# A change to a kernel

A Trainium2 kernel in Tile. Each change is traced through the code before it is run; then its result is given, and at the end why.

## The inputs

From the reference program:

~~~python
D_MODEL = 1024
BATCH = 1
SEQ = 512
DEPTH = 2
N_HEADS = 16
HEAD_DIM = D_MODEL // N_HEADS
D_FF = -(-8 * D_MODEL // (3 * 256)) * 256
N_A_LAYERS = DEPTH // 2
N_B_LAYERS = DEPTH - N_A_LAYERS
BLOCK = 128
ROPE_THETA = 10000.0
NORM_EPS = 1e-6
DILATED_BRANCHES = ((128, 1), (512, 4), (2048, 16))
DEPTH_2 = 1
HG_HEADS = 4
HG_KDIM = 128
HG_VDIM = 128
HG_KWIDTH = HG_HEADS * HG_KDIM
HG_WIDTH = HG_HEADS * HG_VDIM
DA_HEADS = 4
DA_HEAD_DIM = 64
DA_WIDTH = DA_HEADS * 2 * DA_HEAD_DIM
MIX_WIDTH = HG_WIDTH + DA_WIDTH
IN_SIZES = (HG_KWIDTH, HG_KWIDTH, HG_WIDTH, HG_WIDTH, DA_WIDTH, DA_WIDTH, DA_WIDTH)
IN_WIDTH = sum(IN_SIZES)
D_FF_2 = -(-8 * D_MODEL // (3 * 256)) * 256
CHUNK = 64
Q_BLOCK = 128
EPS = 1e-6
N_MOD = 6
_drawn_inputs = setup_inputs
def setup_inputs(seed=0):
    out = dict(first_inputs(seed))
    for name, value in second_inputs(seed + 1).items():
        if name != "x":
            out[name + "_2"] = value
    return out
def setup_inputs(seed=0):
    import zlib
    import numpy as np
    out = dict(_drawn_inputs(seed))
    spreads = {}
    factors = {'norm_mix': 3.272,
     'norm_kv': 8.0,
     'norm_ffn': 2.922,
     'norm_final': 2.708,
     'b_ada_2': 4.443,
     'norm1_w_2': 7.539,
     'hgrn_gnorm_w_2': 8.0,
     'diff_lambda_k1_2': 4.634,
     'diff_lambda_q2_2': 64.0,
     'diff_lambda_k2_2': 64.0,
     'diff_subln_w_2': 64.0,
     'norm2_w_2': 8.0,
     'final_norm_w_2': 7.678}
    for name, (base, spread) in spreads.items():
        noise = np.random.default_rng([zlib.crc32(name.encode()), seed]).standard_normal(out[name].shape)
        drawn = base * np.exp(spread * noise) if base else spread * noise
        out[name] = __import__('jax').numpy.asarray(drawn.astype(out[name].dtype))
    for name, factor in factors.items():
        out[name] = (out[name] * factor).astype(out[name].dtype)
    return out
~~~

## The kernel

This version passes the check below. Parts that the changes do not touch are left out, as marked.

~~~python
import math
from contextlib import ExitStack
import numpy as np
import concourse.bass as bass
import concourse.tile as tile
from concourse import mybir
from concourse._compat import with_exitstack
FT = mybir.dt.float32
FR = mybir.dt.float32r
U8 = mybir.dt.uint8
I32 = mybir.dt.int32
AF = mybir.ActivationFunctionType
OP = mybir.AluOpType
P = 128
T = 512
D = 1024
KT = 8
NTB = 4
FF = 2816
NF = FF // P
HALF = NF // 2
EPS = 1e-6
NEG = -1.0e30
UNIT = 16
LATE = 2
ORDER2 = (0, 1, 2, 3, 4, 5, 6, 7)
LAT = 0.2
RAWBUFS = 2
QKBUFS = 2
VEC = {}
_o = 0
for _n, _w in (("norm_mix0", 8), ("norm_mix1", 8), ("norm_kv", 8), ("norm_ffn0", 8), ("norm_ffn1", 8),
               ("norm_final", 8), ("norm1", 8), ("norm2", 8), ("final", 8), ("c", 8), ("b_ada", 48),
               ("gnorm", 1), ("subln", 1), ("lb", 8), ("lam", 256)):
    VEC[_n] = (_o, _w)
    _o += _w
NVEC = _o
CST = {"tri": 0, "nones": 1, "mask0": 2, "ident": 3}
def weight_plan():
    tiles = []
    gains = {}
    def gain(name, width, i0):
        for hu in range(i0 // 8, len(tiles) // 8):
            gains[hu] = (name, width)
    def form_a(name, m_list, nk=KT, k0=0, c0=0):
        for m in m_list:
            for k in range(nk):
                tiles.append((name, (k0 + k) * P, c0 + m * P))
    def form_b(name, c0):
        for k in range(KT):
            for j in range(4):
                tiles.append((name, k * P, c0 + j * P))
    def pair_k(name, ca, cb):
        for k in range(KT):
            for c in (ca, cb):
                tiles.append((name, k * P, c))
    def out_proj(name, order):
        for ks in (order[:KT - LATE], order[KT - LATE:]):
            for m in range(KT):
                for k in ks:
                    tiles.append((name, k * P, m * P))
    def ffn(g, u, d):
        for half in range(2):
            for f in range(half * HALF, (half + 1) * HALF):
                form_a(g, [f])
                form_a(u, [f])
            form_a(d, range(8), nk=HALF, k0=half * HALF)
# ... lines 68 to 78 left out
    for p in range(8):
        i = len(tiles)
        pair_k("w_kv", p * P, D + p * P)
        gain("norm_kv", 256, i)
        if p % 2 == 0:
            i = len(tiles)
            pair_k("w_q_b", p * P, (p + 1) * P)
            gain("norm_mix1", 256, i)
    out_proj("w_o_b", range(KT))
    ffn("w_gate1", "w_up1", "w_down1")
# ... lines 89 to 101 left out
    ffn("w_ffn_gate_2", "w_ffn_up_2", "w_ffn_down_2")
    return tiles, gains
PLAN, GAINS = weight_plan()
NTILES = len(PLAN)
NUNITS = -(-NTILES // UNIT)
class Core:
    def __init__(self, nc):
        self.nc = nc
        self.pe_t = 0.0
        self.act_t = 0.0
        self.dve_t = 0.0
        self.flags = {}
        self.free = list(range(8))
        self.held = []
        self.threads = []
    def mm(self, out, lhsT, rhs, start, stop, n=512, group=True):
        self.nc.tensor.matmul(out, lhsT, rhs, start=start, stop=stop, skip_group_check=not group)
        self.pe_t += n / 2400.0 * (4 if rhs.dtype == FT else 1) + 0.003
    def tr(self, out, in_, ident):
        self.nc.tensor.transpose(out, in_, ident)
        self.pe_t += 0.11
    def act(self, out, in_, func, n=512, **kw):
        self.nc.scalar.activation(out, in_, func, **kw)
        extra = sum(0.09 for k in ("scale", "bias", "accum_out") if k in kw and not isinstance(kw[k], float))
        self.act_t = max(self.act_t, self.pe_t) + n / 1200.0 + 0.06 + extra
        return self.act_t + LAT
    def _dve(self, n, rate):
        self.dve_t = max(self.dve_t, self.pe_t) + n / rate + 0.07
        return self.dve_t + LAT
    def tt(self, out, a, b, op, n=512):
        self.nc.vector.tensor_tensor(out, a, b, op)
        return self._dve(n, 960.0)
    def ts(self, out, a, s1, s2, op0, op1=None, n=512, fast=True):
        if op1 is None:
            self.nc.vector.tensor_scalar(out, a, s1, None, op0)
        else:
            self.nc.vector.tensor_scalar(out, a, s1, s2, op0, op1)
        return self._dve(n, 1920.0 if fast else 960.0)
    def stt(self, out, a, s, b, op0, op1, n=512):
        self.nc.vector.scalar_tensor_tensor(out, a, s, b, op0, op1)
        return self._dve(n, 960.0)
    def now(self):
        return self.pe_t + LAT
    def set(self, flag, t=0.0):
        self.flags[flag] = t
    def get(self, *flags):
        for f in flags:
            if f not in self.flags:
                yield f
        t = max(self.flags[f] for f in flags)
        if t > self.pe_t:
            yield t
    def alloc(self, n=1):
        if len(self.free) < n:
            yield lambda: len(self.free) >= n
        got, self.free = self.free[:n], self.free[n:]
        return got
    def reserve(self, banks):
        self.held = [b for b in banks if b not in self.free]
        self.free = [b for b in self.free if b not in banks]
    def release(self, banks):
        self.free += [b for b in banks if b not in self.held]
        self.held = [b for b in self.held if b not in banks]
    def spawn(self, gen, prio=10):
        th = [prio, len(self.threads), gen, None, 0.0]
        self.threads.append(th)
    def run(self, main):
        self.spawn(main, 1000)
        live = self.threads
        while live:
            ready = []
            for th in live:
                c = th[3]
                if c is None or (c in self.flags if isinstance(c, str) else c()):
                    ready.append(th)
            assert ready, ([(th[0], th[3]) for th in live], self.free)
            now = [th for th in ready if th[4] <= self.pe_t]
            if now:
                th = min(now, key=lambda q: (q[0], q[1]))
            else:
                th = min(ready, key=lambda q: q[4])
                self.pe_t = th[4]
            th[3], th[4] = None, 0.0
            try:
                r = next(th[2])
            except StopIteration:
                live.remove(th)
                continue
            if isinstance(r, (int, float)):
                th[4] = r
            else:
                th[3] = r
@with_exitstack
def kernel_body(ctx: ExitStack, tc, wst, wada, xT, vec, cst, rope, bias1, alibi, hmask, out):
    nc = tc.nc
    E = Core(nc)
    ctx.enter_context(tc.manual_schedule())
    persist = ctx.enter_context(tc.tile_pool(name="persist", bufs=1))
    wpool = ctx.enter_context(tc.tile_pool(name="wpool", bufs=3))
    tmp = ctx.enter_context(tc.tile_pool(name="tmp", bufs=2))
    psum = ctx.enter_context(tc.tile_pool(name="psum", bufs=1, space=bass.MemoryType.PSUM))
    ps = psum.tile([P, 8, 512], FT, name="ps")
    h = persist.tile([P, KT, T], FT, name="h")
    xh = persist.tile([P, KT, T], FR, name="xh")
    xl = persist.tile([P, KT, T], FR, name="xl")
    vt = persist.tile([P, NVEC], FT, name="vt")
    ident = persist.tile([P, P], FT, name="ident")
    cr = persist.tile([P, 4, P], FR, name="cr")
    ones = persist.tile([P, 1], FT, name="ones")
    mod = persist.tile([P, 48], FT, name="mod")
    sc = persist.tile([P, KT], FT, name="sc")
    acc = persist.tile([P, T], FT, name="acc")
    acc2 = persist.tile([P, T], FT, name="acc2")
    rb = persist.tile([P, T], FT, name="rb")
    rc = persist.tile([P, 4, NTB], FT, name="rc")
    gv = persist.tile([P, 64], FT, name="gv")
    def V(name, k=0, n=1):
        o, _ = VEC[name]
        return vt[:, o + k:o + k + n]
    def C(name):
        return cr[:, CST[name], :]
    raw, half_hi, half_lo = {}, {}, {}
    state = {"loaded": 0, "prepped": 0, "i": 0}
    NHALF = -(-NTILES // 8)
    def load_unit(split=1):
        u = state["loaded"]
        t = wpool.tile([P, UNIT * P], FT, name="wraw", bufs=RAWBUFS)
        n = min(UNIT, NTILES - u * UNIT) * P
        s = n // split
        for i in range(split):
            nc.sync.dma_start(t[:, i * s:(i + 1) * s], wst[u, :, i * s:(i + 1) * s])
        raw[u] = t
        state["loaded"] += 1
    def prep_half(split=1):
# ... lines 236 to 240 left out
        hi = wpool.tile([P, 1024], FR, name="whi")
        lo = wpool.tile([P, 1024], FR, name="wlo")
# ... lines 243 to 249 left out
        else:
            name, w = g
            for i in range(n // w):
                k = PLAN[t0 + i * (w // P)][1] // P
                c = slice(i * w, (i + 1) * w)
                E.act(hi[:, c], src[:, c], AF.Copy, scale=V(name, k), n=w)
                E.stt(lo[:, c], src[:, c], V(name, k), hi[:, c].bitcast(FT), OP.mult, OP.subtract, n=w)
        half_hi[hu], half_lo[hu] = hi, lo
        state["prepped"] += 1
    def wtile(i, n=1, look=2, top=NHALF - 1):
        hu = i // 8
        while state["prepped"] <= min(hu + look, top):
            while state["loaded"] <= min(state["prepped"] // 2 + RAWBUFS - 1, NUNITS - 1):
                load_unit()
            prep_half()
        o = (i % 8) * P
        return half_hi[hu][:, o:o + n * P], half_lo[hu][:, o:o + n * P]
    def take(n):
        i = state["i"]
        state["i"] += n
        return i
    def skip_to_unit():
        state["i"] = -(-state["i"] // UNIT) * UNIT
    HALVES = (slice(0, T // 2), slice(T // 2, T))
    FULL = slice(0, T)
    def xs(k):
        return xh[:, k, :], xl[:, k, :]
    def mm3(o, w, x, first, last, n=T):
        E.mm(o, w[0], x[0], first, False, n=n)
        E.mm(o, w[0], x[1], False, False, n=n)
        E.mm(o, w[1], x[0], False, last, n=n)
    def gemm_a(bank, i0, x=xs, nk=KT, stride=1, look=2, top=NHALF - 1, cols=FULL, hook=None, need=None):
        n = cols.stop - cols.start
        for k in range(nk):
            if need:
                yield from E.get(f"{need}{k}")
            a, b = x(k)
            mm3(ps[:, bank, cols], wtile(i0 + k * stride, look=look, top=top), (a[:, cols], b[:, cols]), k == 0,
                k == nk - 1, n)
            if hook:
                hook(k)
            yield
    def gemm_two(banks, i0, hook=None, need=None, sk=1, sm=KT, halves=None):
        for t, cols in enumerate(halves or (FULL,)):
            for k in range(KT):
                if hook:
                    hook(k)
                if need:
                    yield from E.get(f"{need}{k}_{t}" if halves else f"{need}{k}")
                for y in range(2):
                    mm3(ps[:, banks[y], cols], wtile(i0 + sk * k + sm * y, look=2 - y if sm > 1 else 2),
                        (xh[:, k, cols], xl[:, k, cols]), k == 0, k == KT - 1, cols.stop - cols.start)
                yield
    def gemm_b(banks, i0, hook=None, need=None):
        for k in range(KT):
            if hook:
                hook(k)
            if need:
                yield from E.get(f"{need}{k}")
            wh, wl = wtile(i0 + 4 * k, 4)
            for tb in range(NTB):
                o = ps[:, banks[tb], :]
                a, b = xh[:, k, tb * P:(tb + 1) * P], xl[:, k, tb * P:(tb + 1) * P]
                E.mm(o, a, wh, k == 0, False)
                E.mm(o, a, wl, False, False)
                E.mm(o, b, wh, False, k == KT - 1)
                yield
    def split_hi(k, gain=None):
        if gain is None:
            return E.act(xh[:, k, :], h[:, k, :], AF.Copy)
        return E.act(xh[:, k, :], h[:, k, :], AF.Copy, scale=V(gain, k))
    def split_lo(k, gain=None):
        if gain is None:
            return E.tt(xl[:, k, :], h[:, k, :], xh[:, k, :].bitcast(FT), OP.subtract)
        return E.stt(xl[:, k, :], h[:, k, :], V(gain, k), xh[:, k, :].bitcast(FT), OP.mult, OP.subtract)
    def square(a, k, gain=None, c=FULL):
        q = tmp.tile([P, T], FT, name="sq") if k else a
        n = c.stop - c.start
        if gain is None:
            return q[:, c], E.act(q[:, c], h[:, k, c], AF.Square, n=n)
        return q[:, c], E.act(q[:, c], h[:, k, c], AF.Square, scale=V(gain, k), n=n)
    SPLIT = {"L2": KT - 2, "Z": KT - 2, "F2": 0}
    def update(m, bank, tag, x=True, gain=None, scale=None, gain2=None, after=None, t=None):
        c = FULL if t is None else HALVES[t]
        n = c.stop - c.start
        if scale is None:
            d = E.tt(h[:, m, c], ps[:, bank, c], h[:, m, c], OP.add, n=n)
        else:
            d = E.stt(h[:, m, c], ps[:, bank, c], scale(m), h[:, m, c], OP.mult, OP.add, n=n)
        E.release([bank])
        if tag is None:
            return
        yield d
        if x and after is None:
            d1 = split_hi(m, gain)
            yield d1
            d1 = split_lo(m, gain)
            E.set(f"{tag}x{m}", d1)
        if m:
            yield from E.get(f"{tag}a{m - 1}" + (f"_{t}" if t is not None and m > SPLIT[tag] else ""))
        q, d = square(acc, m, c=c)
        if gain2:
            q2, d2 = square(acc2, m, gain2, c)
        yield d
        if m:
            d = E.tt(acc[:, c], acc[:, c], q, OP.add, n=n)
        if gain2:
            yield d2
            if m:
                d = E.tt(acc2[:, c], acc2[:, c], q2, OP.add, n=n)
        E.set(f"{tag}a{m}" + ("" if t is None else f"_{t}"), d)
        if x and after is not None:
            yield from E.get(f"{after}{m}")
            d1 = split_hi(m, gain)
            yield d1
            d1 = split_lo(m, gain)
            E.set(f"{tag}x{m}", d1)
    ALL = tuple(range(NTB))
    BLOCKS = ((0, 1), (2, 3))
    def col_sums(src, bank, tbs=ALL, c0=0):
        for tb in tbs:
            E.mm(ps[:, bank, c0 + tb:c0 + tb + 1], src[:, tb * P:(tb + 1) * P], ones, True, True, n=16)
    def rsqrt_cols(dst, m, n=NTB):
        t = tmp.tile([P, 3, n], FT, name="rs")
        yield E.act(t[:, 0], m, AF.Ln, n=4)
        yield E.act(t[:, 1], t[:, 0], AF.Exp, scale=-0.5, n=4)
        E.tt(t[:, 2], t[:, 1], t[:, 1], OP.mult, n=4)
        E.tt(t[:, 2], t[:, 2], m, OP.mult, n=4)
        E.ts(t[:, 2], t[:, 2], -0.5, 1.5, OP.mult, OP.add, n=4)
        yield E.tt(dst, t[:, 1], t[:, 2], OP.mult, n=4)
    def rstd_cols(dst, src, bank, width, tbs=ALL):
        col_sums(src, bank, tbs)
        yield E.now()
        n = len(tbs)
        m = tmp.tile([P, n], FT, name="ms")
        yield E.ts(m, ps[:, bank, tbs[0]:tbs[0] + n], 1.0 / width, EPS, OP.mult, OP.add, n=4)
        yield from rsqrt_cols(dst, m, n)
    def bcast(src, bank, tbs=ALL):
        for i, tb in enumerate(tbs):
            E.tr(ps[:, bank, tb * P:(tb + 1) * P], src[:, i:i + 1].to_broadcast([P, P]), ident)
    def norm(tag, cols, banks=None, table=None, gate=None):
        yield from E.get(f"{tag}a{KT - 1}")
        if gate:
            yield from E.get(gate)
        b = banks or (yield from E.alloc())
        preload()
        yield from rstd_cols(rc[:, 0], acc, b[0], D)
        if table:
            preload(table)
        E.set(cols, E.pe_t)
        bcast(rc[:, 0], b[0])
        yield E.now()
        E.set(f"{tag}rb", E.act(rb, ps[:, b[0], :], AF.Copy))
        if banks is None:
            E.release(b)
    LNEXP = "natural_log_exp_and_others"
    SILU = "silu_and_others"
    table = {"now": None}
    def preload(name=LNEXP):
        nc.scalar.preload_act_table_set(name)
        E.act_t += 1.3
    KEYS = (((1, 0), (3, 384)), ((2, 0),), ((0, 0),))
    QRYS = (((2, 0), (0, 384)), ((1, 0),), ((3, 0),))
    GW = (512, 256, 512)
    KPOS = {j: (g, c0) for g, bl in enumerate(KEYS) for j, c0 in bl}
    ZB = (0, 2, 4)
    PASSES = ((0, 0), (0, 1), (1, 0))
    def out_proj(tag, o, flags, xfree, upd, order=tuple(range(KT)), scale=None, halves=None):
        def add_k(k):
            yield from E.get(flags[k])
            yield E.act(xh[:, k, :], o[:, k, :], AF.Copy)
            E.set(f"{tag}k{k}", E.tt(xl[:, k, :], o[:, k, :], xh[:, k, :].bitcast(FT), OP.subtract))
        def partial(m, b):
            yield E.now()
            if scale is None:
                E.tt(h[:, m, :], ps[:, b, :], h[:, m, :], OP.add)
            else:
                E.stt(h[:, m, :], ps[:, b, :], scale(m), h[:, m, :], OP.mult, OP.add)
            E.release([b])
        yield from E.get(xfree)
# ... lines 430 to 458 left out
    def ffn(tag, pool, explicit, upd, split=False):
        ph = [pool.tile([P, T], FR, name=f"ph{i}") for i in range(HALF)]
        pl = [pool.tile([P, T], FR, name=f"pl{i}") for i in range(HALF)]
        def act_chain(half, f, bg, bu):
            if half:
                yield from E.get(f"{tag}d{f}")
            s = pool.tile([P, T], FT, name="fs", bufs=2)
            if explicit:
                yield E.act(s, ps[:, bg, :], AF.Silu)
                d = E.tt(s, ps[:, bu, :], s, OP.mult)
            else:
                yield from E.get(f"{tag}rb")
                g = pool.tile([P, T], FT, name="fg", bufs=2)
                u = pool.tile([P, T], FT, name="fu", bufs=2)
                d = E.tt(g, ps[:, bg, :], rb, OP.mult)
                E.tt(u, ps[:, bu, :], rb, OP.mult)
                yield d
                yield E.act(s, g, AF.Silu)
                d = E.tt(s, s, u, OP.mult)
            E.release([bg, bu])
            yield d
            yield E.act(ph[f], s, AF.Copy)
            E.set(f"{tag}p{half}_{f}", E.tt(pl[f], s, ph[f].bitcast(FT), OP.subtract))
        for half in range(2):
            for f in range(HALF):
                bg, bu = yield from E.alloc(2)
                if half == 0 and f == 0:
                    yield from gemm_two((bg, bu), take(2 * KT), need=f"{tag}x", halves=HALVES if explicit else None)
                else:
                    yield from gemm_a(bg, take(KT))
                    yield from gemm_a(bu, take(KT))
                E.spawn(act_chain(half, f, bg, bu), 4)
            last = KT - 2 if half and split else KT
            for m in range(last):
                b = yield from E.alloc()
                hook = (lambda k: E.set(f"{tag}d{k}", E.now())) if m == KT - 1 else None
                yield from gemm_a(b[0], take(HALF), lambda k: (ph[k], pl[k]), nk=HALF,
                                  need=f"{tag}p{half}_" if m == 0 else None, hook=hook)
                E.spawn(upd(m, b[0], half), 3)
            if last == KT:
                continue
            i = take((KT - last) * HALF)
            for t in range(2):
                for m in range(last, KT):
                    b = yield from E.alloc()
                    yield from gemm_a(b[0], i + (m - last) * HALF, lambda k: (ph[k], pl[k]), nk=HALF, cols=HALVES[t],
                                      top=NHALF - 1 if t else (i + (KT - last) * HALF - 1) // 8)
                    E.spawn(upd(m, b[0], half, t), 3)
# ... lines 507 to 510 left out
    craw = tmp.tile([P, 4, P], FT, name="craw", tag="sq")
# ... lines 512 to 514 left out
    for k in range(3, KT):
        nc.sync.dma_start(h[:, k, :], xT[:, k, :])
    nc.vector.memset(ones, 1.0)
    preload()
    def make_vz(pool):
        vz = [pool.tile([P, NTB, 2, P], FR, name=f"vz{i}") for i in range(2)]
        for t in vz:
            nc.gpsimd.memset(t.bitcast(FT), 0.0)
        return vz
    def evac_v(tag, pool, p, bank, vz, keep=False):
        yield from E.get(f"{tag}0rb")
        f = pool.tile([P, T], FT, name="vT", bufs=2)
# ... lines 527 to 533 left out
        b = yield from E.alloc()
        for j in range(NTB):
            E.tr(ps[:, b[0], j * P:(j + 1) * P], f[:, j * P:(j + 1) * P], ident)
        yield E.now()
        z = ps[:, b[0], :].rearrange("p (j hd e) -> p j hd e", j=NTB, hd=2)
        hi = [vz[0][:, :, hd, hd * 64:(hd + 1) * 64] for hd in range(2)]
        for hd in range(2):
# ... lines 541 to 562 left out
    def attention0(pool):
        o = pool.tile([P, KT, T], FT, name="o")
        vz = make_vz(pool)
        qk = {}
        def evac_qk(p, which, bank, scale, keep=False):
            yield from E.get("A0rb")
            f = pool.tile([P, T], FT, name="qkf", bufs=2)
            d = E.stt(f, ps[:, bank, :], scale, rb, OP.mult, OP.mult)
            E.release([] if keep else [bank])
            if keep:
# ... lines 573 to 576 left out
            hi = pool.tile([P, T], FR, name=which + "hi", bufs=QKBUFS)
            lo = pool.tile([P, T], FR, name=which + "lo", bufs=QKBUFS)
# ... lines 579 to 581 left out
        def first_hook(k):
            if k == 0:
# ... lines 584 to 586 left out
                nc.scalar.activation(cr, craw, AF.Copy)
                nc.vector.tensor_copy(ident, craw[:, 3, :])
            if k + 2 < KT:
                split_hi(k + 2, "norm_mix0")
# ... lines 591 to 595 left out
        def pair(p):
# ... lines 597 to 599 left out
            def chain(g):
# ... lines 601 to 603 left out
                t = e[g] = pool.tile([P, 2, GW[g]], FT, name=f"e{g}")
                yield E.ts(t.bitcast(I32), z[g].bitcast(I32), 0x7FFFFFFF, None, OP.bitwise_and, n=n, fast=False)
                yield E.act(t, t, AF.Exp, scale=-1.0, n=n)
                yield E.act(t, t, AF.Ln, bias=1.0, n=n)
                yield E.stt(t, z[g], 0.0, t, OP.max, OP.add, n=n)
                if p:
                    yield from E.get(f"Asp{g}_{p - 1}")
                hi = pool.tile([P, 2, GW[g]], FR, name=f"sph{g}")
                lo = pool.tile([P, 2, GW[g]], FR, name=f"spl{g}")
# ... lines 613 to 615 left out
            def weights(g):
# ... lines 617 to 625 left out
                hi = pool.tile([P, 2, GW[g]], FR, name=("wh0", "wh1", "sph2")[g])
                lo = pool.tile([P, 2, GW[g]], FR, name=("wl0", "wl1", "spl2")[g])
# ... lines 628 to 632 left out
            def suffix(j):
                g, c0 = KPOS[j]
                for hd in range(2):
                    for j2 in range(3, j - 1, -1):
                        g2, c2 = KPOS[j2]
                        n = T - P * j2
                        for i in range(2):
                            E.mm(ps[:, ZB[g] + hd, c0 + P * (j2 - j):c0 + T - P * j],
                                 C("tri") if j2 == j else C("nones"), sp[g2][i][:, hd, c2:c2 + n],
                                 False, True, n=n, group=False)
# ... lines 643 to 676 left out
        for p in range(8):
            if p == 0:
# ... lines 679 to 682 left out
                E.spawn(pair(p), 10 + p)
            for which, scale in (("q", 0.125), ("k", 1.0))[:2 * (p > 0)]:
                if p >= QKBUFS:
                    yield from E.get(f"Aqk{p - QKBUFS}")
                early = (p, which) == (1, "q")
                b = (5,) if early else (yield from E.alloc())
                yield from gemm_a(b[0], take(KT))
                E.spawn(evac_qk(p, which, b[0], scale, early), 4)
                if which == "k":
                    E.spawn(pair(p), 10 + p)
# ... lines 693 to 698 left out
        yield from out_proj("O0", o, [f"Ao{k}" for k in range(KT)], "Ax",
                            lambda m, b, t: update(m, b, "F0", gain="norm_ffn0", after="O0r"))
    def ada(pool):
        tiles = []
        def load():
            i = len(tiles)
            if i < 6 * KT:
                wt = pool.tile([P, D], FT, name="adaw", bufs=4)
                nc.sync.dma_start(wt, wada[i // KT, i % KT])
                tiles.append(wt)
# ... lines 709 to 713 left out
        for j in range(6):
            a = pool.tile([P, D], FT, name="adacc", bufs=2)
# ... lines 716 to 727 left out
            row = pool.tile([1, D], FT, name="adar", bufs=2)
# ... lines 729 to 731 left out
            r8 = pool.tile([KT, P], FT, name="ada8", bufs=2)
# ... lines 733 to 741 left out
    def softmax_rows(s, g, banks, bias, mx, den):
        d = 0.0
        c = X0[g]
        for i, c0 in QRYS[g]:
            n = P * (i + 1)
            for hd in range(2):
                nc.vector.tensor_tensor_reduce(s[:, hd, c0:c0 + n], ps[:, banks[hd], c0:c0 + n], bias[:, T - n:],
                                               1.0, 2 * NEG, OP.add, OP.max, mx[:, c:c + 1])
                d = E._dve(n + 20, 960.0)
# ... lines 751 to 760 left out
        yield d
        nc.vector.reciprocal(den[:, cs], den[:, cs])
        yield E._dve(16, 960.0)
    def attention1(pool):
        o = pool.tile([P, KT, T], FT, name="o")
        vz = make_vz(pool)
        bias = pool.tile([P, T], FT, name="bias")
        rp = pool.tile([P, 2, T], FT, name="rp")
# ... lines 769 to 771 left out
        def evac_qk(p, which, bank, scale, x):
# ... lines 773 to 775 left out
            f = pool.tile([P, T], FT, name="rf", bufs=2)
            fs = pool.tile([P, T], FT, name="rfs", bufs=2)
            t1 = pool.tile([P, T], FT, name="rt", bufs=2)
            d = E.act(f, ps[:, bank, :], AF.Copy)
            for q4 in range(4):
                s4 = q4 ^ 1
                nc.sync.dma_start(fs[q4 * 32:(q4 + 1) * 32, :], f[s4 * 32:(s4 + 1) * 32, :])
            E.stt(t1, ps[:, bank, :], scale, rp[:, 0, :], OP.mult, OP.mult)
            E.release([bank])
            yield d + 2.4
            yield E.stt(fs, fs, scale, rp[:, 1, :], OP.mult, OP.mult)
            yield E.tt(t1, t1, fs, OP.add)
            if p >= 2:
                yield from E.get(f"Bqk{p - 2}")
            hi = pool.tile([P, T], FR, name=which + "hi", bufs=2)
            lo = pool.tile([P, T], FR, name=which + "lo", bufs=2)
# ... lines 792 to 796 left out
        def rope_scale():
            yield from E.get("B0rb")
            for i in range(2):
                d = E.tt(rp[:, i, :], rp[:, i, :], rb, OP.mult)
            E.set("Brope", d)
        def pair(p):
            last = p == 7
            mx = pool.tile([P, 8], FT, name="mx", bufs=2)
            den = pool.tile([P, 8], FT, name="den", bufs=2)
            s, w = [None] * 3, [None] * 3
            def rows(g):
                s[g] = pool.tile([P, 2, GW[g]], FT, name=f"s{g}")
                yield from softmax_rows(s[g], g, (ZB[g], ZB[g] + 1), bias, mx, den)
                c = X0[g]
                for i, c0 in QRYS[g]:
                    n = P * (i + 1)
                    for hd in range(2):
                        a = s[g][:, hd, c0:c0 + n]
                        if g == 2:
                            d = E.act(a, a, AF.Copy, scale=den[:, c:c + 1], n=n)
                        else:
                            d = E.ts(a, a, den[:, c:c + 1], None, OP.mult, n=n)
                        c += 1
                E.set(f"Bs{g}_{p}", d)
            def weights(g):
# ... lines 822 to 826 left out
                hi = pool.tile([P, 2, GW[g]], FR, name=f"wh{g}")
                lo = pool.tile([P, 2, GW[g]], FR, name=f"wl{g}")
# ... lines 829 to 864 left out
        for p in range(8):
            i = take(2 * KT)
            if p >= 2:
                yield from E.get(f"Bqk{p - 2}")
            b = yield from E.alloc()
            yield from gemm_a(b[0], i, stride=2, look=1, need=None if p else "B0x")
            E.spawn(evac_qk(p, "k", b[0], 1.0, x), 4)
            x += 1
            if p % 2:
                E.spawn(pair(p), 10 + p)
            if p >= 2:
                yield from E.get(f"Bv{p - 2}")
            b = yield from E.alloc()
            yield from gemm_a(b[0], i + 1, stride=2, look=1)
            E.spawn(evac_v("B", pool, p, b[0], vz), 4)
            if p % 2 == 0:
                i = take(2 * KT)
                for y in range(2):
                    if p + y >= 2:
                        yield from E.get(f"Bqk{p + y - 2}")
                    b = yield from E.alloc()
                    yield from gemm_a(b[0], i + y, stride=2, look=1)
                    E.spawn(evac_qk(p + y, "q", b[0], 0.125, x), 4)
                    x += 1
                    if y == 0:
                        E.spawn(pair(p), 10 + p)
        E.set("Bx", E.now())
        yield from out_proj("O1", o, [f"Bo{k}" for k in range(KT)], "Bx",
                            lambda m, b, t: update(m, b, "F1", gain="norm_ffn1", after="O1r"))
    def explicit_x(bank, gain, shift, tag, t):
        c = HALVES[t]
        n = T // 2
        for k in range(KT):
            u = tmp.tile([P, T], FT, name="ut", tag="sq")[:, c]
            yield E.tt(u, ps[:, bank, c], h[:, k, c], OP.mult, n=n)
            E.act(u, u, AF.Identity, scale=gain(k), bias=shift(k), n=n)
            yield E.act(xh[:, k, c], u, AF.Copy, n=n)
            E.set(f"{tag}x{k}_{t}", E.tt(xl[:, k, c], u, xh[:, k, c].bitcast(FT), OP.subtract, n=n))
    def mod_col(j):
        return lambda k: mod[:, j * 8 + k:j * 8 + k + 1]
    ga, gb = gv[:, 0:8], gv[:, 8:16]
    def modulation():
        yield from E.get("mod")
        for g, j, names in ((ga, 8, ("norm1", "norm_final")), (gb, 32, ("norm2",))):
            E.ts(g, mod[:, j:j + 8], 1.0, None, OP.add, n=8)
            for n in names:
                d = E.tt(g, g, V(n, 0, 8), OP.mult, n=8)
        E.set("mods", d)
    def norm_in(t):
        tbs = BLOCKS[t]
        r = slice(tbs[0], tbs[0] + 2)
        yield from E.get("mods", f"L2a{KT - 1}_{t}")
        b = yield from E.alloc(2)
        preload()
        col_sums(acc, b[0], tbs)
        col_sums(acc2, b[0], tbs, NTB)
        yield E.now()
        m = tmp.tile([P, 2, 2], FT, name="mi")
        e = tmp.tile([P, 2], FT, name="me")
        E.ts(m[:, 0, :], ps[:, b[0], r], 1.0 / D, EPS, OP.mult, OP.add, n=4)
        E.ts(e, m[:, 0, :], EPS, None, OP.mult, n=4)
        yield E.stt(m[:, 1, :], ps[:, b[0], NTB + tbs[0]:NTB + tbs[0] + 2], 1.0 / D, e, OP.mult, OP.add, n=4)
        rr = tmp.tile([P, 2, 2], FT, name="ri")
        yield from rsqrt_cols(rr.rearrange("p a b -> p (a b)"), m.rearrange("p a b -> p (a b)"))
        bcast(rr[:, 1, :], b[1], tbs)
        E.tt(rc[:, 0, r], rr[:, 0, :], rr[:, 0, :], OP.max, n=4)
        yield E.now()
        yield from explicit_x(b[1], lambda k: ga[:, k:k + 1], mod_col(0), "L2", t)
        E.release(b)
        E.set(f"L2n{t}")
    def residual_in():
        yield from E.get("L2n0", "L2n1")
        b = yield from E.alloc()
        bcast(rc[:, 0], b[0])
        yield E.now()
        yield E.act(rb, ps[:, b[0], :], AF.Copy)
        E.release(b)
        for k in range(KT):
            E.stt(h[:, k, :], h[:, k, :], V("norm_final", k), rb, OP.mult, OP.mult)
            yield E.dve_t + 1.0
        E.set("L2h", E.dve_t)
    def norm_half(tag, t, bank):
        tbs = BLOCKS[t]
        yield from E.get(f"{tag}a{KT - 1}_{t}")
        b = yield from E.alloc(2)
        bank += b
        preload()
        r = tmp.tile([P, 2], FT, name="rh")
        yield from rstd_cols(r, acc, b[0], D, tbs)
        bcast(r, b[1], tbs)
        yield E.now()
    def norm_mid(tag, t, gain, shift):
        b = []
        yield from norm_half(tag, t, b)
        yield from explicit_x(b[1], gain, shift, tag, t)
        if t:
            preload(SILU)
        E.release(b)
    def head_norm(pool, bank, width, gain, dst):
        yield E.now()
        q = pool.tile([P, T], FT, name="hsq", bufs=2)
        d = E.act(q, ps[:, bank, :], AF.Square)
        yield d
        E.act(dst, ps[:, bank, :], AF.Copy)
        c = tmp.tile([P, NTB], FT, name="hc")
        yield from rstd_cols(c, q, bank, width)
        bcast(c, bank)
        yield E.now()
        yield E.stt(dst, dst, gain, ps[:, bank, :], OP.mult, OP.mult)
    def layer2(pool):
        o = pool.tile([P, KT, T], FT, name="o")
        vh = pool.tile([P, NTB, 512], FT, name="vh")
        va = pool.tile([P, NTB, 512], FT, name="va")
        hm = pool.tile([P, 7, P], U8, name="hm")
        hmf = pool.tile([P, 7, P], FT, name="hmf", tag="at", bufs=2)
        nc.sync.dma_start(hmf, hmask)
        fq, qk = {}, {}
        lb, om, nlam, sub = gv[:, 16:20], gv[:, 20:24], gv[:, 24:25], gv[:, 25:26]
        def setup():
            t = gv[:, 32:48]
            l0, l1 = V("lb", 0, 4), V("lb", 4, 4)
            nc.vector.tensor_copy(hm, hmf)
            E.tt(t[:, 0:4], l0, l1, OP.max, n=4)
            E.tt(t[:, 4:8], l0, t[:, 0:4], OP.subtract, n=4)
            E.tt(t[:, 8:12], l1, t[:, 0:4], OP.subtract, n=4)
            lp = pool.tile([P, 2, 64], FT, name="lp")
            for i in range(2):
                nc.vector.tensor_tensor_reduce(lp[:, i, :], V("lam", 128 * i, 64), V("lam", 128 * i + 64, 64), 1.0,
                                               0.0, OP.mult, OP.add, t[:, 12 + i:13 + i])
                d = E._dve(64, 960.0)
            yield d
            yield E.act(t[:, 4:14], t[:, 4:14], AF.Exp, n=10)
            E.tt(t[:, 0:4], t[:, 4:8], t[:, 8:12], OP.add, n=4)
            nc.vector.reciprocal(t[:, 0:4], t[:, 0:4])
            E.tt(lb, t[:, 4:8], t[:, 0:4], OP.mult, n=4)
            E.ts(om, lb, -1.0, 1.0, OP.mult, OP.add, n=4)
            E.tt(nlam, t[:, 13:14], t[:, 12:13], OP.subtract, n=1)
            E.ts(nlam, nlam, -0.2, None, OP.add, n=1)
            E.set("Csetup", E.ts(sub, V("subln"), 0.8, None, OP.mult, n=1))
        def evac_f(hd, bank):
            yield from E.get("Csetup")
            if hd >= 2:
                yield from E.get(f"Chgo{hd - 2}")
            f = pool.tile([P, T], FT, name="hf", bufs=2)
            k = pool.tile([P, T], FT, name="hk", bufs=2)
            fq[hd] = [f, k]
            yield E.act(f, ps[:, bank, :], AF.Sigmoid)
            E.release([bank])
            yield E.ts(f, f, om[:, hd:hd + 1], lb[:, hd:hd + 1], OP.mult, OP.add)
            E.set(f"Cf{hd}", E.ts(k, f, -1.0, 1.0, OP.mult, OP.add))
        def evac_q(hd, bank):
            if hd >= 2:
                yield from E.get(f"Chgo{hd - 2}")
            q = pool.tile([P, T], FT, name="hq", bufs=2)
            fq["q", hd] = q
            E.set(f"Chq{hd}", E.act(q, ps[:, bank, :], AF.Copy))
            E.release([bank])
        def evac_a(hd, which, bank):
            if hd >= 1:
                yield from E.get(f"Cqk{hd - 1}")
            hi = pool.tile([P, T], FR, name=which + "hi")
            lo = pool.tile([P, T], FR, name=which + "lo")
            qk[which, hd] = (hi, lo)
            scale = 0.125 if which == "q" else 1.0
            yield E.act(hi, ps[:, bank, :], AF.Copy, scale=scale)
            d = E.stt(lo, ps[:, bank, :], scale, hi.bitcast(FT), OP.mult, OP.subtract)
            E.release([bank])
            E.set(f"C{which}{hd}", d)
        def evac_g(hd, bank):
            yield from E.get(f"Chgo{hd}")
            sg = pool.tile([P, T], FT, name="sg", tag="hf", bufs=2)
            yield E.act(sg, ps[:, bank, :], AF.Silu)
            E.release([bank])
            E.set(f"Co{hd}", E.tt(o[:, hd, :], o[:, hd, :], sg, OP.mult))
        def vcols(dst, flag):
            b = yield from E.alloc(4)
            yield from gemm_b(b, take(32))
            def evac():
                yield E.now()
                for tb in range(NTB):
                    d = E.act(dst[:, tb, :], ps[:, b[tb], :], AF.Copy)
                    E.release([b[tb]])
                E.set(flag, d)
            E.spawn(evac(), 4)
        def one(evac, *args, need=None):
            b = yield from E.alloc()
            yield from gemm_a(b[0], take(KT), need=need)
            E.spawn(evac(*args, b[0]), 4)
        def hgrn(heads):
            for hd in heads:
# ... lines 1055 to 1057 left out
                at = pool.tile([P, 10, P], FT, name="at", bufs=2)
                a4 = at[:, 0:4, :]
                def blocks(b):
                    for t4 in range(4):
                        c = slice(t4 * P, (t4 + 1) * P)
                        E.mm(ps[:, b, c], k[:, c], q[:, c], True, True, n=P)
# ... lines 1064 to 1071 left out
                for lv in range(9):
# ... lines 1073 to 1075 left out
                    if lv < 7:
                        blocks(b[0])
                    elif lv == 7:
                        E.mm(ps[:, b[0], 0:P], k[:, 0:P], q[:, P:2 * P], True, True, n=P)
                        E.mm(ps[:, b[0], P:2 * P], k[:, 2 * P:3 * P], q[:, 3 * P:], True, True, n=P)
# ... lines 1081 to 1097 left out
                    if lv < 7:
                        nc.vector.copy_predicated(a4, hm[:, lv:lv + 1, :].to_broadcast([P, 4, P]), p4)
                        E._dve(T, 960.0)
                    elif lv == 7:
                        E.act(at[:, 4:6, :], p4[:, 0:2, :], AF.Copy, n=256)
                    else:
# ... lines 1104 to 1117 left out
        AB = (0, 2, 0)
        TB = (0, 2, 1)
        def attn():
            for hd in range(4):
                yield from E.get("Cva")
                al = pool.tile([P, T], FT, name="al")
                nc.sync.dma_start(al, alibi[hd])
                avh = pool.tile([P, NTB, P], FR, name="avh")
                avl = pool.tile([P, NTB, P], FR, name="avl")
# ... lines 1127 to 1131 left out
                mx = pool.tile([P, 8], FT, name="mx")
                den = pool.tile([P, 8], FT, name="den")
                s, w = [None] * 3, [None] * 3
                def rows(g):
                    s[g] = pool.tile([P, 2, GW[g]], FT, name=f"s{g}")
# ... lines 1137 to 1149 left out
                def weights(g):
                    n = GW[g]
                    yield E.now()
                    z = ps[:, TB[g], 0:n]
                    hi = pool.tile([P, n], FR, name=f"wh{g}")
                    lo = pool.tile([P, n], FR, name=f"wl{g}")
                    w[g] = (hi, lo)
                    yield E.act(hi, z, AF.Copy, n=n)
                    E.set(f"Cw{g}_{hd}", E.tt(lo, z, hi.bitcast(FT), OP.subtract, n=n))
# ... lines 1159 to 1203 left out
        for hd in range(2, 4):
            yield from one(evac_f, hd)
            yield from one(evac_q, hd)
        yield lambda: all(b in E.free for b in range(4))
        E.reserve(range(4))
        E.spawn(attn(), 9)
# ... lines 1210 to 1213 left out
            yield from one(evac_g, hd)
        E.set("Cx", E.now())
        yield from E.get("L2h")
        yield from out_proj("O2", o, [f"Co{k}" for k in range(KT)], "Cx",
                            lambda m, b, t: update(m, b, "F2", x=False, scale=mod_col(2), t=t), ORDER2,
                            mod_col(2), HALVES)
    def final(t):
        c = HALVES[t]
        b = []
        yield from norm_half("Z", t, b)
        for k in range(KT):
            E.stt(h[:, k, c], h[:, k, c], V("final", k), ps[:, b[1], c], OP.mult, OP.mult, n=T // 2)
            nc.sync.dma_start(out[:, k, c], h[:, k, c])
            yield E.dve_t
    def down(nxt, **kw):
        def upd(m, b, half, t=None):
            return update(m, b, nxt if half else None, scale=kw.get("scale"), x=kw.get("x", True),
                          gain2=kw.get("gain2"), t=t)
        return upd
    def main():
        with tc.tile_pool(name="attn0", bufs=1) as pool:
            yield from attention0(pool)
        with tc.tile_pool(name="ffn0", bufs=1) as pool:
            E.spawn(norm("F0", "F0rc", table=SILU), 2)
            E.spawn(ada(pool), 500)
            E.spawn(modulation(), 400)
            yield from ffn("F0", pool, False, down("B0"))
            yield from E.get("mods")
        skip_to_unit()
        with tc.tile_pool(name="attn1", bufs=1) as pool:
            yield from attention1(pool)
        with tc.tile_pool(name="ffn1", bufs=1) as pool:
            E.spawn(norm("F1", "F1rc", table=SILU), 2)
            yield from ffn("F1", pool, False, down("L2", x=False, gain2="norm_final"), split=True)
        with tc.tile_pool(name="layer2", bufs=1) as pool:
            for t in range(2):
                E.spawn(norm_in(t), 2)
            E.spawn(residual_in(), 20)
            yield from layer2(pool)
        with tc.tile_pool(name="ffn2", bufs=1) as pool:
            for t in range(2):
                E.spawn(norm_mid("F2", t, lambda k: gb[:, k:k + 1], mod_col(3)), 2)
            yield from ffn("F2", pool, True, down("Z", x=False, scale=mod_col(5)), split=True)
        for t in range(2):
            E.spawn(final(t), 2)
    E.run(main())
def _cols(a):
    return np.ascontiguousarray(a.reshape(-1, P).T)
def _constants():
    f = np.float32
    s = np.arange(P)
    cst = np.stack([
        np.where(s[:, None] >= s[None, :], -1.0, 0.0),
        -np.ones((P, P)),
        np.where(s[:, None] >= s[None, :], NEG, 0.0),
        np.eye(P),
    ]).astype(f).transpose(1, 0, 2)
    inv = (10000.0 ** (-np.arange(0, 64, 2, dtype=f) / f(64))).astype(f)
    ang = np.arange(T, dtype=f)[:, None] * inv[None, :]
    co, si = np.cos(ang).astype(f).T, np.sin(ang).astype(f).T
    rope = np.stack([np.concatenate([co] * 4), np.concatenate([-si, si] * 2)], axis=1)
    dist = (3 * P + s)[:, None] - np.arange(T)[None, :]
    mult = (dist <= 128).astype(int) + (dist % 4 == 0) + (dist % 16 == 0)
    ok = (dist >= 0) & (mult > 0)
    bias1 = np.where(ok, np.log(np.maximum(mult, 1)), NEG).astype(f)
    alibi = np.stack([np.where(dist >= 0, -(2.0 ** (-2.0 * (i + 1))) * dist, NEG) for i in range(4)]).astype(f)
    hm = np.zeros((P, 7, P), f)
    for lv in range(7):
        hh = 1 << lv
        b = s // hh
        hm[:, lv, :] = (b[:, None] // 2 == b[None, :] // 2) & (b[:, None] % 2 == 0) & (b[None, :] % 2 == 1)
    c = np.ascontiguousarray
    return dict(cst=c(cst), rope=c(rope), bias1=bias1, alibi=alibi, hmask=hm)
def pack(inputs):
    a = {k: np.asarray(v) for k, v in inputs.items()}
    w = {"w_qkv_a": a["w_qkv_a"][0], "w_o_a": a["w_o_a"][0], "w_kv": a["w_kv"], "w_q_b": a["w_q_b"][0],
         "w_o_b": a["w_o_b"][0], "w_in_2": a["w_in_2"][0], "w_out_2": a["w_out_2"][0],
         "w_ffn_gate_2": a["w_ffn_gate_2"][0], "w_ffn_up_2": a["w_ffn_up_2"][0], "w_ffn_down_2": a["w_ffn_down_2"][0]}
# ... lines 1292 to 1302 left out
    parts = {"norm_mix0": _cols(a["norm_mix"][0]), "norm_mix1": _cols(a["norm_mix"][1]), "norm_kv": _cols(a["norm_kv"]),
             "norm_ffn0": _cols(a["norm_ffn"][0]), "norm_ffn1": _cols(a["norm_ffn"][1]),
             "norm_final": _cols(a["norm_final"]), "norm1": _cols(a["norm1_w_2"][0]), "norm2": _cols(a["norm2_w_2"][0]),
             "final": _cols(a["final_norm_w_2"]), "c": _cols(a["c_2"][0]), "b_ada": _cols(a["b_ada_2"][0]),
             "gnorm": _cols(a["hgrn_gnorm_w_2"][0]), "subln": _cols(a["diff_subln_w_2"][0]),
             "lb": np.concatenate([_cols(a["hgrn_lb_logits_2"][i]) for i in range(2)], axis=1),
             "lam": np.broadcast_to(np.concatenate(lam)[None, :], (P, 256))}
    vec = np.ascontiguousarray(np.concatenate([parts[n] for n in VEC], axis=1))
    return dict(wst=wst, wada=wada, xT=xT, vec=vec, **_constants())
_ORDER = ("wst", "wada", "xT", "vec", "cst", "rope", "bias1", "alibi", "hmask")
def kernel(**inputs):
# ... lines 1314 to 1317 left out
    args = [nc.dram_tensor(n, arrays[n].shape, mybir.dt.from_np(arrays[n].dtype), kind="ExternalInput").ap()
            for n in _ORDER]
    out = nc.dram_tensor("out", (P, KT, T), FT, kind="ExternalOutput").ap()
# ... lines 1321 to 1323 left out
    got = r.results[0]["out"]
    return np.ascontiguousarray(got.transpose(1, 0, 2).reshape(D, T).T[None])
~~~

## The check

Each version is built for the chip and then run in the instruction-level simulator with its race detector on. The run must end, and the outputs must be finite and agree with the reference within bounds. A version can fail by a data race, a semaphore race, a deadlock, NaN or inf, wrong values, a read of memory that it has not written, or a refusal by the build. The simulator fills memory that was never written with NaN and refuses most reads of bytes that still belong to an earlier tile. Tile gives a tile its slot at its first write; tiles of one tag take their slots in the order in which the code first writes them, while other ready work may be reordered; a deadlock over slots is found when the kernel is built.

## Change 1, to the kernel above

~~~diff
--- before.py
+++ after.py
@@ -323,11 +323,16 @@
             return E.tt(xl[:, k, :], h[:, k, :], xh[:, k, :].bitcast(FT), OP.subtract)
         return E.stt(xl[:, k, :], h[:, k, :], V(gain, k), xh[:, k, :].bitcast(FT), OP.mult, OP.subtract)
     def square(a, k, gain=None, c=FULL):
-        q = tmp.tile([P, T], FT, name="sq") if k else a
         n = c.stop - c.start
+        if k == 0:
+            q = a[:, c]
+        elif n == T:
+            q = tmp.tile([P, T], FT, name="sq")
+        else:
+            q = tmp.tile([P, n], FT, name="sqh", bufs=4)
         if gain is None:
-            return q[:, c], E.act(q[:, c], h[:, k, c], AF.Square, n=n)
-        return q[:, c], E.act(q[:, c], h[:, k, c], AF.Square, scale=V(gain, k), n=n)
+            return q, E.act(q, h[:, k, c], AF.Square, n=n)
+        return q, E.act(q, h[:, k, c], AF.Square, scale=V(gain, k), n=n)
     SPLIT = {"L2": KT - 2, "Z": KT - 2, "F2": 0}
     def update(m, bank, tag, x=True, gain=None, scale=None, gain2=None, after=None, t=None):
         c = FULL if t is None else HALVES[t]
@@ -370,7 +375,7 @@
         for tb in tbs:
             E.mm(ps[:, bank, c0 + tb:c0 + tb + 1], src[:, tb * P:(tb + 1) * P], ones, True, True, n=16)
     def rsqrt_cols(dst, m, n=NTB):
-        t = tmp.tile([P, 3, n], FT, name="rs")
+        t = tmp.tile([P, 3, n], FT, name="rs", bufs=4)
         yield E.act(t[:, 0], m, AF.Ln, n=4)
         yield E.act(t[:, 1], t[:, 0], AF.Exp, scale=-0.5, n=4)
         E.tt(t[:, 2], t[:, 1], t[:, 1], OP.mult, n=4)
@@ -381,7 +386,7 @@
         col_sums(src, bank, tbs)
         yield E.now()
         n = len(tbs)
-        m = tmp.tile([P, n], FT, name="ms")
+        m = tmp.tile([P, n], FT, name="ms", bufs=4)
         yield E.ts(m, ps[:, bank, tbs[0]:tbs[0] + n], 1.0 / width, EPS, OP.mult, OP.add, n=4)
         yield from rsqrt_cols(dst, m, n)
     def bcast(src, bank, tbs=ALL):
@@ -895,7 +900,7 @@
         c = HALVES[t]
         n = T // 2
         for k in range(KT):
-            u = tmp.tile([P, T], FT, name="ut", tag="sq")[:, c]
+            u = tmp.tile([P, n], FT, name="ut", bufs=3)
             yield E.tt(u, ps[:, bank, c], h[:, k, c], OP.mult, n=n)
             E.act(u, u, AF.Identity, scale=gain(k), bias=shift(k), n=n)
             yield E.act(xh[:, k, c], u, AF.Copy, n=n)
@@ -915,16 +920,17 @@
         r = slice(tbs[0], tbs[0] + 2)
         yield from E.get("mods", f"L2a{KT - 1}_{t}")
         b = yield from E.alloc(2)
-        preload()
+        if t == 0:
+            preload()
         col_sums(acc, b[0], tbs)
         col_sums(acc2, b[0], tbs, NTB)
         yield E.now()
-        m = tmp.tile([P, 2, 2], FT, name="mi")
-        e = tmp.tile([P, 2], FT, name="me")
+        m = tmp.tile([P, 2, 2], FT, name="mi", bufs=4)
+        e = tmp.tile([P, 2], FT, name="me", bufs=4)
         E.ts(m[:, 0, :], ps[:, b[0], r], 1.0 / D, EPS, OP.mult, OP.add, n=4)
         E.ts(e, m[:, 0, :], EPS, None, OP.mult, n=4)
         yield E.stt(m[:, 1, :], ps[:, b[0], NTB + tbs[0]:NTB + tbs[0] + 2], 1.0 / D, e, OP.mult, OP.add, n=4)
-        rr = tmp.tile([P, 2, 2], FT, name="ri")
+        rr = tmp.tile([P, 2, 2], FT, name="ri", bufs=4)
         yield from rsqrt_cols(rr.rearrange("p a b -> p (a b)"), m.rearrange("p a b -> p (a b)"))
         bcast(rr[:, 1, :], b[1], tbs)
         E.tt(rc[:, 0, r], rr[:, 0, :], rr[:, 0, :], OP.max, n=4)
@@ -948,8 +954,9 @@
         yield from E.get(f"{tag}a{KT - 1}_{t}")
         b = yield from E.alloc(2)
         bank += b
-        preload()
-        r = tmp.tile([P, 2], FT, name="rh")
+        if t == 0:
+            preload()
+        r = tmp.tile([P, 2], FT, name="rh", bufs=4)
         yield from rstd_cols(r, acc, b[0], D, tbs)
         bcast(r, b[1], tbs)
         yield E.now()
@@ -966,7 +973,7 @@
         d = E.act(q, ps[:, bank, :], AF.Square)
         yield d
         E.act(dst, ps[:, bank, :], AF.Copy)
-        c = tmp.tile([P, NTB], FT, name="hc")
+        c = tmp.tile([P, NTB], FT, name="hc", bufs=4)
         yield from rstd_cols(c, q, bank, width)
         bcast(c, bank)
         yield E.now()
@@ -981,9 +988,10 @@
         fq, qk = {}, {}
         lb, om, nlam, sub = gv[:, 16:20], gv[:, 20:24], gv[:, 24:25], gv[:, 25:26]
         def setup():
+            nc.vector.tensor_copy(hm, hmf)
+            yield from E.get("L2n1")
             t = gv[:, 32:48]
             l0, l1 = V("lb", 0, 4), V("lb", 4, 4)
-            nc.vector.tensor_copy(hm, hmf)
             E.tt(t[:, 0:4], l0, l1, OP.max, n=4)
             E.tt(t[:, 4:8], l0, t[:, 0:4], OP.subtract, n=4)
             E.tt(t[:, 8:12], l1, t[:, 0:4], OP.subtract, n=4)
@@ -1244,18 +1252,18 @@
             yield from attention1(pool)
         with tc.tile_pool(name="ffn1", bufs=1) as pool:
             E.spawn(norm("F1", "F1rc", table=SILU), 2)
+            for t in range(2):
+                E.spawn(norm_in(t), 2)
+            E.spawn(residual_in(), 20)
             yield from ffn("F1", pool, False, down("L2", x=False, gain2="norm_final"), split=True)
         with tc.tile_pool(name="layer2", bufs=1) as pool:
             for t in range(2):
-                E.spawn(norm_in(t), 2)
-            E.spawn(residual_in(), 20)
+                E.spawn(norm_mid("F2", t, lambda k: gb[:, k:k + 1], mod_col(3)), 2)
             yield from layer2(pool)
         with tc.tile_pool(name="ffn2", bufs=1) as pool:
             for t in range(2):
-                E.spawn(norm_mid("F2", t, lambda k: gb[:, k:k + 1], mod_col(3)), 2)
+                E.spawn(final(t), 2)
             yield from ffn("F2", pool, True, down("Z", x=False, scale=mod_col(5)), split=True)
-        for t in range(2):
-            E.spawn(final(t), 2)
     E.run(main())
 def _cols(a):
     return np.ascontiguousarray(a.reshape(-1, P).T)
~~~

### Trace

**Step 1: hunks in order.**
- `square`: result is `a[:, c]` for k = 0, tag `sq` (2 slots, 2048 B) at full width, otherwise new tag `sqh` (4 slots, [P, 256]).
- `rs`, `ms`: 4 slots instead of 2.
- `explicit_x`: `u` is [P, 256], own tag `ut`, 3 slots, no longer in `sq`.
- `norm_in`: `preload()` only for t = 0; `mi`, `me`, `ri` get 4 slots.
- `norm_half`: same preload condition; `rh` gets 4 slots.
- `head_norm`: `hc` gets 4 slots.
- `setup`: copy to `hm` comes first, then a wait on flag `L2n1`.
- `main`: `norm_in` and `residual_in` spawned before ffn F1, `norm_mid("F2")` before `layer2`, `final` before ffn F2. They touch acc, acc2, xh, xl, h, rb, rc and PSUM banks.

**Step 2: shapes.** At k = 0, t = 0, `q = a[:, c]` is acc columns 0:256 and Square writes exactly those. At k = 6, t = 1, `q` is the [P, 256] tile. `E.tt(acc[:, c], acc[:, c], q, OP.add, n=n)` receives 256 against 256. At full width c is 0:512 and q is [P, 512]. In `explicit_x`, `E.tt(u, ps[:, bank, c], h[:, k, c], ...)` writes all 256 columns of u before `E.act(u, u, AF.Identity...)` reads them. The last subtract also has 256 columns in each operand. The multiply reads one PSUM tensor and one SBUF tensor, and its output is fp32. Shapes and first writers agree.

**Step 3: can `sqh` run out of slots?** Tag L2 has gain2, so each update holds q and q2. Half-width updates are m = 6, 7 for t = 0, 1. m6/t0 and m6/t1 both wait on `L2a5`, since `m > SPLIT[tag]` is false for 6. m7/t0 waits on `L2a6_0` and m7/t1 on `L2a6_1`. Each chain therefore has one live update with two tiles, four in all. The first writes come in the order of the `E.act` calls, and a chain's third tile is only requested after its own chain's two adds have been issued. Z has no gain2, giving two live. F2 has SPLIT 0, giving one per chain. Four slots suffice. The full-width tag `sq` keeps at most two live, because update m waits for `a{m-1}`, set after both adds.

**Step 4: `ut` and the small tiles.** Each `explicit_x` thread issues its last read of u before its next k. Two threads, t = 0 and 1, hold two tiles against three slots. For `norm_in` and `norm_half`, `mi`, `me`, `ri`, `rh`, `rs` and `ms` each have one tile per thread and two threads, against four. `rs` and `ms` are also used by `head_norm`, but hgrn work must produce Co flags before O2, so `norm_mid` does not overlap it. Closed.

**Step 5: does early `norm_in` overwrite xh still needed by F1?** It starts on `L2a7_0`. That flag is set after the down product m = 7, t = 0, in half 1. The gate and up products of half 1, the last readers of xh and xl in ffn, stand in the loop `for f in range(HALF)` before any half-1 down. The remaining t = 1 downs read `ph` and `pl`, not xh. Writes to `xh[:, k, c]` are thus issued after every reader, and Tile places the write-after-read waits.

**Step 6: acc, acc2 and h for the half.** `L2a7_0` is set after the acc2 add, and depends through `L2a6_0` and `L2a5` on every earlier update. All h columns 0:256 have been updated by then, since each update writes h before squaring. The t = 1 updates touch columns 256:512 only. `residual_in` rescales h after `L2n0` and `L2n1`, both set after the last read in `explicit_x`. It overwrites rb only then; F1's `act_chain` reads of rb precede the end of the first half-1 down. No stale value arises.

**Step 7: early `norm_mid` against O2.** It writes xh columns 0:256 after `F2a7_0`. That requires all eight t = 0 updates, each spawned after its product. `out_proj` is partly left out (lines 430 to 458), so the exact product loop is unseen. The printed call passes HALVES and the update takes t, which fits t = 0 products over columns 0:256 finished for every m first. The t = 1 products would read columns 256:512, which `norm_mid(0)` leaves alone; `norm_mid(1)` waits for `F2a7_1`. The F2 ffn's first gemm needs `F2x{k}_0` and `F2x{k}_1`. No printed line contradicts it.

**Step 8: PSUM banks.** In F1, `norm_in(0)` takes two banks, `norm_in(1)` two, and a down one at a time. Updates release theirs without needing a new bank. Could `layer2` take the banks that `norm_in(1)` needs while `setup` waits on `L2n1`? If its first product needs L2x flags, it cannot finish before `norm_in(1)` has written, so at most four banks (`vcols`) join the four of the two `norm_in` threads: eight. Lines 1159 to 1203 are partly left out, so that gating is not visible. The line before `E.reserve(range(4))` waits for those banks to be free first. `final` keeps its two banks per half, four in total, and the t = 1 downs of F2 fit in the other four.

**Step 9: dropped preloads.** Ln and Exp for t = 1 need the set from t = 0. In F1, every Silu was issued before the last downs. In `layer2`, Sigmoid comes after `yield from E.get("Csetup")`, and `setup` now waits for `L2n1`, hence after `norm_in(1)`. Silu in `evac_g` comes after `Chgo`, later still. In F2, Silu needs `F2x` of both halves, and `preload(SILU)` runs in t = 1 after its own Ln and Exp; t = 0 is well ahead, its flag coming from the earlier products. Square, Copy and Identity are fillers in every set, as the Trainium skill's ScalarE page states for copy and identity. A missing function would give garbage, but a load is put before each activation that needs one. Closed.

**Step 10: early `final`.** `Za7_0` requires all t = 0 updates. `final(0)` writes h columns 0:256 and stores them; the t = 1 updates touch only the other half. acc columns 256:512 are separate from the first half's. The `ffn2` pool may close while `final` lives, but `final` uses no tile of it, only tmp and persist tiles and ps. `run` continues while threads live.

**Step 11: `setup`.** `hmf` is loaded before `setup` runs and its copy is still before any yield, so the `at` slot is released as before. `gv[:, 32:48]` is disjoint from ga and gb.

**Step 12: space.** Growth is 4096 + 3072 B plus under 1 KiB of small tiles. Persist is about 60032 B, wpool 40960, tmp now about 12300. The printed layer2 tiles come to about 95700 B, making about 209000 of about 212800. Lines of hgrn and attn are left out, so the total cannot be formed; this stays a residual risk for the build.

**Step 13: forecast.** No fault follows from the printed lines. The riskiest new access is `norm_in(0)` writing xh during F1's last downs, closed by the gate and up loop standing before the downs and by `L2a7_0`. What remains is unseen space and the left-out part of `out_proj`. A pass is expected.

Verdict before the run: it passes the check (chance of passing: 77 in 100).

### Result

The version passed the check.

## Why change 1 passed

A near version deadlocked:

~~~text
DeadlockException: Deadlock detected!
Tile ut_9646 (needed by I-9647, InstTensorTensor from kernel.py::132) is waiting for a slot of tag 'sq' of pool 'tmp' (bufs=2); all of that tag's slots are held by sq_9641, sq_9643.
Tile wraw_9861 (needed by I-9862, InstDMACopy from kernel.py::232) is waiting for a slot of tag 'wraw' (without tag= or offset=, a tile's tag is its name) of pool 'wpool' (bufs=2); all of that tag's slots are held by wraw_9539, wraw_9649.
If the tiles on a line above must be live at the same time, raise bufs= for their tag or give some of them another tag.
  line 1324, in kernel: with tile.TileContext(nc) as tc:
~~~

From that version to this one (the hunks that bear on the fault; 5 others are left out):

~~~diff
--- before.py
+++ after.py
@@ -324,9 +324,14 @@
         return E.stt(xl[:, k, :], h[:, k, :], V(gain, k), xh[:, k, :].bitcast(FT), OP.mult, OP.subtract)
     def square(a, k, gain=None, c=FULL):
-        q = tmp.tile([P, T], FT, name="sq") if k else a
         n = c.stop - c.start
+        if k == 0:
+            q = a[:, c]
+        elif n == T:
+            q = tmp.tile([P, T], FT, name="sq")
+        else:
+            q = tmp.tile([P, n], FT, name="sqh", bufs=4)
         if gain is None:
-            return q[:, c], E.act(q[:, c], h[:, k, c], AF.Square, n=n)
-        return q[:, c], E.act(q[:, c], h[:, k, c], AF.Square, scale=V(gain, k), n=n)
+            return q, E.act(q, h[:, k, c], AF.Square, n=n)
+        return q, E.act(q, h[:, k, c], AF.Square, scale=V(gain, k), n=n)
     SPLIT = {"L2": KT - 2, "Z": KT - 2, "F2": 0}
     def update(m, bank, tag, x=True, gain=None, scale=None, gain2=None, after=None, t=None):
@@ -896,5 +901,5 @@
         n = T // 2
         for k in range(KT):
-            u = tmp.tile([P, T], FT, name="ut", tag="sq")[:, c]
+            u = tmp.tile([P, n], FT, name="ut", bufs=3)
             yield E.tt(u, ps[:, bank, c], h[:, k, c], OP.mult, n=n)
             E.act(u, u, AF.Identity, scale=gain(k), bias=shift(k), n=n)
~~~

Moving `norm_in` before `ffn("F1", ...)` lets `explicit_x` for t = 0 run while t = 1 updates are unfinished. `update` squares into `q` and `q2`, executes `yield d`, and only later issues the adds that read and free them. Another thread can issue a vector instruction in that gap.

In the near version `u` came from `tag="sq"`, which had two slots. The message shows both held by sq_9641 and sq_9643, with ut_9646 waiting at I-9647. That pair is likely one update's `q` and `q2`. Their adds are likely behind I-9647 on the vector queue, so the slot never frees. The message does not name the adds. The wraw line is likely a consequence.

Here `u` has its own tag `ut` and half-width squares use `sqh`, `bufs=4`. Each `ut` slot is last read by the `xl` subtract, issued before that thread's next `u`. Each half's chain holds at most two `sqh` tiles, because m = 7 waits for `L2a6_0` or `L2a6_1`, set after both adds.

In the earlier kernel `norm_in` was spawned only after all of ffn F1, so the last adds were likely issued first. The section on the check says that a tile gets its slot at its first write, and the message says that the slots belong to a tag. That a slot is freed once the tile's last reader has run is inferred.

On a chip. No chip run of this version is shown, and a pass in the simulator leaves that open.

The trace in hindsight. Steps 3 and 4 decided it: `sqh` has four live tiles in four slots, and `ut` has two threads on three slots. Recounts agree: persist 60032 B, wpool 40960 B, tmp 12288 B, printed layer2 tiles 95680 B, together 208960 of about 212800 B. The trace never asked what `u` sharing `sq` with a square pair would do, which was the nearest failure; step 13 named the `xh` write instead. Steps 7, 8 and 12 rested on left-out lines of `out_proj`, hgrn and attn. The pass settles those doubts for the build and simulator, including bank allocation and space.

To carry over. When a thread is started earlier under a manual schedule, check each pool tag it shares with threads it can now overlap: a tile request issued between another tile's write and its releasing read, on the releasing engine's queue, can close a cycle.
